# A change to a kernel

A Trainium2 kernel in Tile for eight cores. Each change is traced through the code before it is run; then its result is given, and at the end why.

## The inputs

From the reference program:

~~~python
D_MODEL = 1024
BATCH = 1
SEQ = 1024
DEPTH = 1
ATT_HEADS = 8
ATT_HEAD_DIM = 64
ATT_WIDTH = ATT_HEADS * ATT_HEAD_DIM
Q_BLOCK = 128
CONV_WIDTH = 512
CONV_TAPS = 31
SC_WIDTH = 512
SC_TAPS = 3
N_BRANCH = 3
_IN_SIZES = (ATT_WIDTH, ATT_WIDTH, ATT_WIDTH, ATT_HEADS,
             CONV_WIDTH, CONV_WIDTH, SC_WIDTH, SC_WIDTH, SC_WIDTH)
IN_COLS = sum(_IN_SIZES)
IN_SPLITS = [sum(_IN_SIZES[:i + 1]) for i in range(len(_IN_SIZES) - 1)]
N_EXPERTS = 32
N_GROUPS = 8
EXPERTS_PER_GROUP = N_EXPERTS // N_GROUPS
TOP_K = 2
EXPERT_FF = 512
DISPATCH_BLOCK = 256
DEEPNORM_ALPHA = (2 * DEPTH) ** 0.25
DEEPNORM_BETA = (8 * DEPTH) ** -0.25
LN_EPS = 1e-5
kernel_name = "fox_conformer_shortconv_grouped_moe_deepnorm"
_drawn_inputs = setup_float32
def setup_float32(seed: int = 0) -> dict:
    key = jax.random.key(0)
    ks = jax.random.split(key, 24)
    f32 = jnp.float32
    L, D = DEPTH, D_MODEL
    nrm = lambda k, shape: jax.random.normal(k, shape, f32)
    x = nrm(ks[0], (BATCH, SEQ, D))
    w_in = nrm(ks[1], (L, D, IN_COLS)) * D ** -0.5
    b_forget = 3.0 + 0.1 * nrm(ks[2], (L, ATT_HEADS))
    conv_w = nrm(ks[3], (L, CONV_TAPS, CONV_WIDTH)) * CONV_TAPS ** -0.5
    conv_b = 0.02 * nrm(ks[4], (L, CONV_WIDTH))
    conv_ln_g = 1.0 + 0.02 * nrm(ks[5], (L, CONV_WIDTH))
    conv_ln_b = 0.02 * nrm(ks[6], (L, CONV_WIDTH))
    sc_w = nrm(ks[7], (L, SC_TAPS, SC_WIDTH)) * SC_TAPS ** -0.5
    w_branch = nrm(ks[8], (L, N_BRANCH, ATT_WIDTH, D)) * (ATT_WIDTH ** -0.5 * DEEPNORM_BETA)
    w_gate = nrm(ks[9], (L, N_BRANCH, D, D)) * D ** -0.5
    b_gate = 0.02 * nrm(ks[10], (L, N_BRANCH, D))
    w_out = nrm(ks[11], (L, D, D)) * (D ** -0.5 * DEEPNORM_BETA)
    ln1_g = 1.0 + 0.02 * nrm(ks[12], (L, D))
    ln1_b = 0.02 * nrm(ks[13], (L, D))
    w_up = nrm(ks[14], (L, N_EXPERTS, D, 2 * EXPERT_FF)) * D ** -0.5
    w_down = nrm(ks[15], (L, N_EXPERTS, EXPERT_FF, D)) * (EXPERT_FF ** -0.5 * DEEPNORM_BETA)
    ln2_g = 1.0 + 0.02 * nrm(ks[16], (L, D))
    ln2_b = 0.02 * nrm(ks[17], (L, D))
    w_router = nrm(ks[18], (D, N_EXPERTS)) * D ** -0.5
    b_router = 0.01 * nrm(ks[19], (N_EXPERTS,))
    return {"x": x, "w_in": w_in, "b_forget": b_forget, "conv_w": conv_w,
            "conv_b": conv_b, "conv_ln_g": conv_ln_g, "conv_ln_b": conv_ln_b,
            "sc_w": sc_w, "w_branch": w_branch, "w_gate": w_gate, "b_gate": b_gate,
            "w_out": w_out, "ln1_g": ln1_g, "ln1_b": ln1_b, "w_up": w_up,
            "w_down": w_down, "ln2_g": ln2_g, "ln2_b": ln2_b,
            "w_router": w_router, "b_router": b_router}
def setup_float32(seed=0):
    import zlib
    import numpy as np
    out = dict(_drawn_inputs(seed))
    spreads = {}
    factors = {'b_forget': 34.808,
     'conv_b': 3.859,
     'conv_ln_g': 4.329,
     'conv_ln_b': 7.729,
     'b_gate': 5.446,
     'ln2_g': 8.203,
     'ln2_b': 8.23}
    for name, (base, spread) in spreads.items():
        noise = np.random.default_rng([zlib.crc32(name.encode()), seed]).standard_normal(out[name].shape)
        drawn = base * np.exp(spread * noise) if base else spread * noise
        out[name] = __import__('jax').numpy.asarray(drawn.astype(out[name].dtype))
    for name, factor in factors.items():
        out[name] = (out[name] * factor).astype(out[name].dtype)
    return out
def setup_inputs():
    return {k: jnp.asarray(v).astype(jnp.bfloat16) for k, v in setup_float32(0).items()}
~~~

## The kernel

This version passes the check below. Parts that the changes do not touch are left out, as marked.

~~~python
import concourse.bass as bass
import concourse.tile as tile
from concourse import mybir
BF = mybir.dt.bfloat16
F16 = mybir.dt.float16
F32 = mybir.dt.float32
AF = mybir.ActivationFunctionType
ALU = mybir.AluOpType
AX = mybir.AxisListType
A8 = ("core_a", "core_b", "hbm")
G = [list(range(8))]
ALPHA = 2.0 ** 0.25
# ... lines 13 to 18 stand in the diff
        "w_down": (None, A8, None, None),
        "w_gate": (None, None, None, A8),
        "b_gate": (None, None, A8),
        "conv_w": (None, None, A8),
        "conv_b": (None, A8),
        "sc_w": (None, None, A8),
        "b_forget": (None, A8),
    }
def kernel(tc, ins, outs):
    nc = tc.nc
    V, S, PE, GP, SY = nc.vector, nc.scalar, nc.tensor, nc.gpsimd, nc.sync
    pid = nc.sync.partition_id()
    with tc.sbuf_pool(name="big", bufs=1) as big, tc.sbuf_pool(name="sb", bufs=1) as sb, tc.psum_pool(name="pw", bufs=2) as pw, tc.psum_pool(name="pn", bufs=4) as pn, tc.sbuf_pool(name="tmp", bufs=2) as tp:
        def wide():
            return pw.tile([128, 1024], F32, name="wide", tag="wide")
# ... lines 34 to 98 stand in the diff
        GP.affine_select(ident[:], ones[:], pattern=[[-1, 128]], compare_op=ALU.is_equal, fill=0.0, base=0, channel_multiplier=1)
        nident = sb.tile([128, 128], BF, name="nident")
# ... lines 101 to 106 stand in the diff
        GP.affine_select(tris[:], ones[:], pattern=[[1, 128]], compare_op=ALU.is_gt, fill=0.0, base=0, channel_multiplier=-1)
        zero = sb.tile([128, 128], BF, name="zero")
        GP.memset(zero[:], 0.0)
        mS = sb.tile([128, 128], BF, name="mS")
        GP.affine_select(mS[:], zero[:], pattern=[[-1, 128]], compare_op=ALU.is_ge, fill=NEG, base=0, channel_multiplier=1)
        mT = sb.tile([128, 128], BF, name="mT")
        GP.affine_select(mT[:], zero[:], pattern=[[1, 128]], compare_op=ALU.is_ge, fill=NEG, base=0, channel_multiplier=-1)
        o512 = sb.tile([128, 128], BF, name="o512")
        GP.memset(o512[:], 1.0 / 512.0)
        rvc = sb.tile([31, 33], BF, name="rvc")
        GP.affine_select(rvc[:], ones[0:31, 0:33], pattern=[[1, 33]], compare_op=ALU.is_equal, fill=0.0, base=-31, channel_multiplier=1)
        rvs = sb.tile([3, 5], BF, name="rvs")
        GP.affine_select(rvs[:], ones[0:3, 0:5], pattern=[[1, 5]], compare_op=ALU.is_equal, fill=0.0, base=-3, channel_multiplier=1)
        io = sb.tile([128, 384], F32, name="io")
        GP.iota(io[:], pattern=[[1, 384]], base=0, channel_multiplier=0, allow_small_or_imprecise_dtypes=True)
        iob = sb.tile([128, 128], BF, name="iob")
        GP.iota(iob[:], pattern=[[1, 128]], base=0, channel_multiplier=0, allow_small_or_imprecise_dtypes=True)
        g8 = sb.tile([128, 8], F32, name="g8")
        GP.iota(g8[:], pattern=[[1, 8]], base=0, channel_multiplier=0, allow_small_or_imprecise_dtypes=True)
        r8 = sb.tile([128, 8], F32, name="r8")
# ... lines 127 to 170 stand in the diff
            V.tensor_copy(kT[0:64, h * 512:(h + 1) * 512], p[64:128, :])
        for h in range(2):
            p = narrow()
            pv = p[:, 0:260].rearrange("p (t c) -> p t c", t=4)
            for t in range(4):
                for k in range(8):
                    PE.matmul(pv[:, t], lhsT=xT[:, k, (4 * h + t) * 128:(4 * h + t + 1) * 128], rhs=wz[:, k, 448:513], start=(k == 0), stop=(k == 7))
            S.copy(vaug[:, 4 * h:4 * h + 4, 0:64], pv[:, :, 0:64])
            V.tensor_scalar(fz[:, 4 * h:4 * h + 4], pv[:, :, 64], bfb[:, 0:1], None, ALU.add)
        fa = sb.tile([128, 8], F32, name="fa")
        V.scalar_tensor_tensor(out=fa[:], in0=fz[:], scalar=-1.0, in1=fz[:], op0=ALU.mult, op1=ALU.max)
        fe = sb.tile([128, 8], F32, name="fe")
        S.activation(fe[:], fa[:], AF.Exp, scale=-1.0)
        fl = sb.tile([128, 8], F32, name="fl")
        S.activation(fl[:], fe[:], AF.Ln, bias=1.0)
        ls = sb.tile([128, 8], F32, name="ls")
        V.scalar_tensor_tensor(out=ls[:], in0=fz[:], scalar=0.0, in1=fl[:], op0=ALU.min, op1=ALU.subtract)
        cp = narrow()
        PE.matmul(cp[:, 0:8], lhsT=trif[:], rhs=ls[:], start=True, stop=False)
        for t in range(7):
            PE.matmul(cp[:, t + 1:8], lhsT=onesf[:], rhs=ls[:, t:t + 1].to_broadcast([128, 7 - t]), start=False, stop=(t == 6))
        nc3 = sb.tile([128, 8, 3], BF, name="nc3")
        cr = sb.tile([128, 8], F32, name="cr")
        cr2 = sb.tile([128, 8], F32, name="cr2")
        V.tensor_scalar(nc3[:, :, 0], cp[:, 0:8], -1.0, None, ALU.mult)
        V.scalar_tensor_tensor(out=cr[:], in0=cp[:, 0:8], scalar=-1.0, in1=nc3[:, :, 0], op0=ALU.mult, op1=ALU.subtract)
        V.tensor_copy(nc3[:, :, 1], cr[:])
        V.tensor_tensor(cr2[:], cr[:], nc3[:, :, 1], op=ALU.subtract)
        V.tensor_copy(nc3[:, :, 2], cr2[:])
        crow = wide()
# ... lines 201 to 210 stand in the diff
        for h in range(2):
            p = narrow()
            proj(128, 128, h, p[:])
            th = tp.tile([64, 512], F32, name="th", tag="t2k", bufs=3)
# ... lines 215 to 236 stand in the diff
            scc = tp.tile([64, 512], F32, name="scc", tag="t2k", bufs=3)
            S.copy(scc[:], p[64:128, :])
            for q in range(2):
                V.tensor_tensor(t2[q * 64:(q + 1) * 64, 1 + 256 * h:257 + 256 * h], p[0:64, q::2], scc[:, q::2], op=ALU.mult)
            p2 = narrow()
            proj(384, 64, h, p2[0:64, :])
            S.copy(scb[:, h * 512:(h + 1) * 512], p2[0:64, :])
# ... lines 244 to 256 stand in the diff
                sp = wide()
                n = (qt + 1) * 128
                for c0 in range(0, n, 512):
                    c1 = min(n, c0 + 512)
                    last = c1 == n
                    PE.matmul(sp[:, c0:c1], lhsT=qT[0:67, qt * 128:(qt + 1) * 128], rhs=kT[0:67, c0:c1], start=True, stop=not last)
                    if last:
                        PE.matmul(sp[:, n - 128:n], lhsT=ident[:], rhs=mS[:], start=False, stop=True)
                V.tensor_reduce(out=mcol[:, qt:qt + 1], in_=sp[:, 0:n], axis=AX.X, op=ALU.max)
                PE.matmul(mrow[96:97, (qt % 4) * 128:(qt % 4 + 1) * 128], lhsT=mcol[:, qt:qt + 1], rhs=nident[:], start=True, stop=True)
            V.tensor_copy(qT[96:97, h * 512:(h + 1) * 512], mrow[96:97, :])
            op = narrow()
            nk = 4 * h + 4
            for kt in range(nk):
                lo = max(0, kt * 128 - h * 512)
                sp = narrow()
                diag = kt >= 4 * h
                PE.matmul(sp[:, lo:512], lhsT=kT[0:97, kt * 128:(kt + 1) * 128], rhs=qT[0:97, h * 512 + lo:(h + 1) * 512], start=True, stop=not diag)
                if diag:
                    PE.matmul(sp[:, lo:lo + 128], lhsT=ident[:], rhs=mT[:], start=False, stop=True)
                pt = tp.tile([128, 512], F16, name="pt", bufs=3)
                S.activation(pt[:, lo:512], sp[:, lo:512], AF.Exp)
                PE.matmul(op[:, lo:512], lhsT=vaug[:, kt], rhs=pt[:, lo:512], start=(kt == 0), stop=(kt == nk - 1))
            rl = tp.tile([64, 512], F32, name="rl", tag="t2k", bufs=3)
# ... lines 281 to 286 stand in the diff
        for n in range(3):
            for h in range(2):
                p = narrow()
                for k in range(8):
# ... lines 291 to 299 stand in the diff
        V.tensor_scalar(clf[:], clb[:], 0.5, None, ALU.mult)
# ... lines 301 to 398 stand in the diff
        V.tensor_tensor(ge[:], ej, ei, op=ALU.is_ge)
        V.tensor_tensor(ge[:], ge[:], gt[:], op=ALU.subtract)
        V.tensor_tensor(ge[:], ge[:], L44[:].unsqueeze(1).to_broadcast([128, 8, 4, 4]), op=ALU.mult)
        V.tensor_tensor(ge[:], ge[:], gt[:], op=ALU.add)
        rk = small([128, 8, 4], "rk")
        V.tensor_reduce(out=rk[:], in_=ge[:], axis=AX.X, op=ALU.add)
        es = small([128, 8, 4], "es")
        V.scalar_tensor_tensor(out=es[:], in0=rk[:], scalar=1.5, in1=e[:], op0=ALU.is_lt, op1=ALU.mult)
        sg = small([128, 8], "sg")
        V.tensor_reduce(out=sg[:], in_=es[:], axis=AX.X, op=ALU.add)
        sm = small([128, 1], "sm")
        V.tensor_reduce(out=sm[:], in_=sg[:], axis=AX.X, op=ALU.max)
        oi = small([128, 8], "oi")
        V.scalar_tensor_tensor(out=oi[:], in0=sg[:], scalar=sm[:, 0:1], in1=r8[:], op0=ALU.is_equal, op1=ALU.mult)
        om = small([128, 1], "om")
        V.tensor_reduce(out=om[:], in_=oi[:], axis=AX.X, op=ALU.max)
        oh = small([128, 8], "oh")
        V.tensor_scalar(oh[:], oi[:], om[:, 0:1], None, ALU.is_equal)
        ohb = small([128, 8], "ohb", BF)
# ... lines 418 to 423 left out
        V.tensor_reduce(out=pos[:], in_=tmp8[:], axis=AX.X, op=ALU.add)
# ... lines 425 to 428 left out
        f2 = small([128, 1], "f2")
        V.tensor_scalar(f2[:], pos[:], 31.5, None, ALU.is_gt)
        V.tensor_tensor(f1[:], f1[:], f2[:], op=ALU.add)
        sid = small([128, 1], "sid")
        V.scalar_tensor_tensor(out=sid[:], in0=f1[:], scalar=112.0, in1=pos[:], op0=ALU.mult, op1=ALU.add)
        V.tensor_tensor(sid[:], sid[:], gid16[:], op=ALU.add)
        rsm = small([128, 1], "rsm")
        V.reciprocal(rsm[:], sm[:])
        wsel = small([128, 8, 4], "wsel")
        V.tensor_tensor(wsel[:], es[:], oh[:].unsqueeze(2).to_broadcast([128, 8, 4]), op=ALU.mult)
        w4 = small([128, 4], "w4")
        V.tensor_reduce(out=w4[:], in_=wsel[:].rearrange("p g j -> p j g"), axis=AX.X, op=ALU.add)
        V.tensor_scalar(w4[:], w4[:], rsm[:, 0:1], None, ALU.mult)
        x1w = small([128, 8], "x1w", BF)
        V.tensor_copy(x1w[:, 0:4], w4[:])
        V.tensor_tensor(x1w[:, 4:8], w4[:], x1w[:, 0:4], op=ALU.subtract)
        P = sb.tile([128, NF * 128], BF, name="P")
        V.tensor_scalar(P[:], io[:], sid[:, 0:1], None, ALU.is_equal)
        PT = sb.tile([128, NF, 128], BF, name="PT")
        ptp = narrow(BF, 1024)
# ... lines 449 to 472 stand in the diff
        epv = ep[:, 0:NF * 4].rearrange("p (f j) -> p f j", f=NF)
        PE.matmul(epv, lhsT=tris[:], rhs=mk[:], start=True, stop=False)
        for f in range(NF - 1):
            PE.matmul(epv[:, f + 1:NF, :], lhsT=ones[:], rhs=mk[:, f:f + 1, :].to_broadcast([128, NF - 1 - f, 4]), start=False, stop=(f == NF - 2))
        epos = small([128, NF, 4], "epos")
        V.scalar_tensor_tensor(out=epos[:], in0=epv, scalar=1.0, in1=mk[:], op0=ALU.add, op1=ALU.mult)
        V.tensor_scalar(epos[:], epos[:], -1.0, None, ALU.add)
        Sel = big.tile([128, NF, 4, C], BF, name="Sel", offset=143872)
        SelW = big.tile([128, NF, 4, C], BF, name="SelW", offset=146944)
        for f in range(NF):
            for j in range(4):
                V.tensor_scalar(Sel[:, f, j], iob[:], epos[:, f, j:j + 1], None, ALU.is_equal)
        for f in range(NF):
            for j in range(4):
                GP.tensor_scalar(SelW[:, f, j], Sel[:, f, j], wv[:, f, j:j + 1], None, ALU.mult)
        xg = big.tile([128, 8, 4 * C], BF, name="xg", offset=106752)
        for k in range(8):
            p = narrow()
            for f in range(NF):
                PE.matmul(p[:], lhsT=xr[:, f, k * 128:(k + 1) * 128], rhs=Sel[:, f].rearrange("p j c -> p (j c)"), start=(f == 0), stop=(f == NF - 1))
# ... lines 493 to 497 left out
        for f in range(NF):
            pt = narrow(BF, 1024)
# ... lines 500 to 503 left out
        for j in range(4):
# ... lines 505 to 509 left out
            for ft in range(4):
                for k in range(8):
                    PE.matmul(pav[:, ft], lhsT=wu[j][:, k, ft * 128:(ft + 1) * 128], rhs=xg[:, k, j * C:(j + 1) * C], start=(k == 0), stop=(k == 7))
            sl = tp.tile([128, 512], F32, name="sl", tag="t2k", bufs=3)
            S.activation(sl[:], pg[:], AF.Silu)
            hT = tp.tile([128, 4, C], BF, name="hT")
            V.tensor_tensor(hT[:].rearrange("p a c -> p (a c)"), sl[:], pa[:], op=ALU.mult)
            p = wide()
            for h in range(2):
                for ft in range(4):
                    PE.matmul(p[:, h * 512:(h + 1) * 512], lhsT=hT[:, ft], rhs=wd[j][:, ft, h * 512:(h + 1) * 512], start=(ft == 0), stop=(ft == 3))
            S.copy(yj[j][:, 0:512], p[:, 0:512])
            V.tensor_copy(yj[j][:, 512:1024], p[:, 512:1024])
        ys = big.tile([128, NF, 1024], BF, name="ys", offset=137728)
        for f in range(NF):
            p = wide()
            for h in range(2):
                for j in range(4):
                    PE.matmul(p[:, h * 512:(h + 1) * 512], lhsT=MT[:, j, f], rhs=yj[j][:, h * 512:(h + 1) * 512], start=(j == 0), stop=(j == 3))
# ... lines 529 to 543 stand in the diff
            cc.wait_inc(cc.sems[0], inc, acquire=[oa[:]])
        for t in range(8):
            (SY if t % 2 == 0 else S).dma_start(out=outs[0][0, t * 128:(t + 1) * 128, :], in_=oa[:, t])
~~~

## The check

Each version is built for the chip and then run in the instruction-level simulator with its race detector on. The run must end, and the outputs must be finite and agree with the reference within bounds. A version can fail by a data race, a semaphore race, a deadlock, NaN or inf, wrong values, a read of memory that it has not written, or a refusal by the build. The simulator fills memory that was never written with NaN and refuses most reads of bytes that still belong to an earlier tile. Tile gives a tile its slot at its first write; tiles of one tag take their slots in the order in which the code first writes them, while other ready work may be reordered; a deadlock over slots is found when the kernel is built.

## Change 1, to the kernel above

~~~diff
--- before.py
+++ after.py
@@ -13,6 +13,7 @@
 EPS = 1e-5
 NF = 3
 NEG = -1e30
+SYNC = mybir.DependencyInfo(mybir.DependencyClass.Sync, mybir.DependencyReason.DATA)
 def input_shard_spec():
     return {
         "w_up": (None, A8, None, None),
@@ -34,65 +35,81 @@
         def narrow(dt=F32, n=512):
             return pn.tile([128, n], dt, name="nar", tag="nar")
         wz = big.tile([128, 8, 513], BF, name="wz", offset=65536)
-        xn = big.tile([128, 8, 1024], BF, name="xn", offset=49152)
+        xn = [big.tile([128, 4, 1024], BF, name=f"xn{i}", offset=49152 + 8192 * i) for i in range(2)]
         def ldw(c0, off, n=64):
             return SY.dma_start(out=wz[:, :, c0:c0 + n], in_=ins["w_in"][0, :, bass.ds(off + pid * n, n)].rearrange("(p k) c -> p k c", k=8))
         x = ins["x"]
+        def ldx(t):
+            S.dma_start(out=xn[t // 4][:, t % 4], in_=x[0, t * 128:(t + 1) * 128, :])
+        cw = sb.tile([31, 64], BF, name="cw")
+        sw = sb.tile([3, 64], BF, name="sw")
+        cbb = sb.tile([128, 1], BF, name="cbb")
+        bfb = sb.tile([128, 1], BF, name="bfb")
+        bgb = sb.tile([128, 3], BF, name="bgb")
+        wg = big.tile([128, 3, 8, 128], BF, name="wg", offset=131328)
         for t in range(4):
-            S.dma_start(out=xn[:, t], in_=x[0, t * 128:(t + 1) * 128, :])
+            ldx(t)
         ldw(0, 0)
         ldw(64, 512)
+        for t in range(4, 8):
+            ldx(t)
         ldw(448, 1024)
         ldw(512, 1536, 1)
-        for t in range(4, 8):
-            S.dma_start(out=xn[:, t], in_=x[0, t * 128:(t + 1) * 128, :])
         ldw(128, 1544)
         ldw(192, 2056)
+        S.dma_start(out=bfb[:], in_=ins["b_forget"][0:1, 0:1].to_broadcast([128, 1]))
+        S.dma_start(out=cw[:], in_=ins["conv_w"][0])
+        S.dma_start(out=sw[:], in_=ins["sc_w"][0])
+        S.dma_start(out=cbb[0:64], in_=ins["conv_b"][0, :].rearrange("(p o) -> p o", o=1))
+        S.dma_start(out=cbb[64:128], in_=ins["conv_b"][0, :].rearrange("(p o) -> p o", o=1))
+        S.dma_start(out=bgb[:], in_=ins["b_gate"][0].rearrange("n p -> p n"))
         ldw(256, 3080)
         ldw(320, 3592)
         ldw(384, 2568)
-        cw = sb.tile([31, 64], BF, name="cw")
-        S.dma_start(out=cw[:], in_=ins["conv_w"][0])
-        sw = sb.tile([3, 64], BF, name="sw")
-        S.dma_start(out=sw[:], in_=ins["sc_w"][0])
-        cbb = sb.tile([128, 1], BF, name="cbb")
-        S.dma_start(out=cbb[0:64], in_=ins["conv_b"][0, :].rearrange("(p o) -> p o", o=1))
-        S.dma_start(out=cbb[64:128], in_=ins["conv_b"][0, :].rearrange("(p o) -> p o", o=1))
-        bfb = sb.tile([128, 1], BF, name="bfb")
-        S.dma_start(out=bfb[:], in_=ins["b_forget"][0:1, 0:1].to_broadcast([128, 1]))
-        bgb = sb.tile([128, 3], BF, name="bgb")
-        S.dma_start(out=bgb[:], in_=ins["b_gate"][0].rearrange("n p -> p n"))
+        for n in range(3):
+            SY.dma_start(out=wg[:, n], in_=ins["w_gate"][0, n].rearrange("(p k) c -> p k c", k=8))
         cgb = sb.tile([128, 4], BF, name="cgb")
-        S.dma_start(out=cgb[:], in_=ins["conv_ln_g"][0, :].rearrange("(k p) -> p k", p=128))
+        SY.dma_start(out=cgb[:], in_=ins["conv_ln_g"][0, :].rearrange("(k p) -> p k", p=128))
         clb = sb.tile([128, 4], BF, name="clb")
-        S.dma_start(out=clb[:], in_=ins["conv_ln_b"][0, :].rearrange("(k p) -> p k", p=128))
-        wg = big.tile([128, 3, 8, 128], BF, name="wg", offset=131328)
-        for n in range(3):
-            S.dma_start(out=wg[:, n], in_=ins["w_gate"][0, n].rearrange("(p k) c -> p k c", k=8))
+        SY.dma_start(out=clb[:], in_=ins["conv_ln_b"][0, :].rearrange("(k p) -> p k", p=128))
+        chain = []
+        def paced(out, in_, after=None):
+            d = SY.dma_start(out=out, in_=in_)
+            if after is not None:
+                tc.add_manual_dep(d.ins, after.ins.name, SYNC, reason="pace")
+            if len(chain) >= 3:
+                tc.add_manual_dep(d.ins, chain[-3].ins.name, SYNC, reason="pace")
+            chain.append(d)
+            return d
         wb = big.tile([128, 3, 4, 1024], BF, name="wb", offset=106752)
         for n in (1, 2, 0):
-            SY.dma_start(out=wb[:, n], in_=ins["w_branch"][0, n].rearrange("(k p) c -> p k c", p=128))
+            for i in range(2):
+                paced(wb[:, n, 2 * i:2 * i + 2], ins["w_branch"][0, n, 256 * i:256 * i + 256].rearrange("(k p) c -> p k c", p=128))
         wo = big.tile([128, 8, 1024], BF, name="wo", offset=90368)
-        for i in range(2):
-            SY.dma_start(out=wo[:, 4 * i:4 * i + 4], in_=ins["w_out"][0, 512 * i:512 * i + 512].rearrange("(k p) c -> p k c", p=128))
+        for i in range(4):
+            paced(wo[:, 2 * i:2 * i + 2], ins["w_out"][0, 256 * i:256 * i + 256].rearrange("(k p) c -> p k c", p=128))
         xo = sb.tile([128, 1024], BF, name="xo")
-        SY.dma_start(out=xo[:], in_=x[0, bass.ds(pid * 128, 128), :])
+        paced(xo[:], x[0, bass.ds(pid * 128, 128), :])
         lnv = {}
-        for nm in ("ln1_g", "ln1_b", "ln2_g", "ln2_b"):
+        for nm in ("ln1_g", "ln1_b"):
             t_ = sb.tile([128, 1024], BF, name=nm, tag="ln" + nm[-1])
             SY.dma_start(out=t_[:], in_=ins[nm][0:1, :].to_broadcast([128, 1024]))
             lnv[nm] = t_
+        gcb = sb.tile([128, 2, 8], BF, name="gcb")
+        for i, nm in enumerate(("ln1_g", "ln1_b")):
+            SY.dma_start(out=gcb[:, i], in_=ins[nm][0, :].rearrange("(k p) -> p k", p=128))
         wr = sb.tile([128, 8, 32], BF, name="wr")
         SY.dma_start(out=wr[:], in_=ins["w_router"][:, :].rearrange("(k p) e -> p k e", p=128))
         br_ = sb.tile([1, 32], BF, name="br_")
         SY.dma_start(out=br_[:], in_=ins["b_router"][:].rearrange("(o e) -> o e", o=1))
         wu, wd = {}, {}
-        def load_moe(j):
+        def load_moe(j, after=None):
             wu[j] = big.tile([128, 8, 1024], BF, name=f"wu{j}", offset=(0, 24576, 49152, 73984)[j])
             wd[j] = big.tile([128, 4, 1024], BF, name=f"wd{j}", offset=(16384, 40960, 65536, 90368)[j])
-            for hf in range(2):
-                SY.dma_start(out=wu[j][:, 4 * hf:4 * hf + 4], in_=ins["w_up"][0, j, 512 * hf:512 * hf + 512].rearrange("(k p) f -> p k f", p=128))
-            SY.dma_start(out=wd[j][:], in_=ins["w_down"][0, j].rearrange("(k p) f -> p k f", p=128))
+            for q in range(4):
+                paced(wu[j][:, 2 * q:2 * q + 2], ins["w_up"][0, j, 256 * q:256 * q + 256].rearrange("(k p) f -> p k f", p=128), after)
+            for q in range(2):
+                paced(wd[j][:, 2 * q:2 * q + 2], ins["w_down"][0, j, 256 * q:256 * q + 256].rearrange("(k p) f -> p k f", p=128), after)
         ones = sb.tile([128, 128], BF, name="ones")
         GP.memset(ones[:], 1.0)
         ident = sb.tile([128, 128], BF, name="ident")
@@ -101,6 +118,8 @@
         V.tensor_scalar(nident[:], ident[:], -1.0, None, ALU.mult)
         onesf = sb.tile([128, 128], F32, name="onesf")
         GP.memset(onesf[:], 1.0)
+        identf = sb.tile([128, 128], F32, name="identf")
+        GP.affine_select(identf[:], onesf[:], pattern=[[-1, 128]], compare_op=ALU.is_equal, fill=0.0, base=0, channel_multiplier=1)
         trif = sb.tile([128, 128], F32, name="trif")
         GP.affine_select(trif[:], onesf[:], pattern=[[1, 128]], compare_op=ALU.is_ge, fill=0.0, base=0, channel_multiplier=-1)
         tris = sb.tile([128, 128], BF, name="tris")
@@ -127,44 +146,42 @@
         GP.iota(r8[:], pattern=[[-1, 8]], base=8, channel_multiplier=0, allow_small_or_imprecise_dtypes=True)
         L44 = sb.tile([128, 4, 4], F32, name="L44")
         GP.affine_select(L44[:], onesf[:, 0:16].rearrange("p (a b) -> p a b", a=4), pattern=[[1, 4], [-1, 4]], compare_op=ALU.is_gt, fill=0.0, base=0, channel_multiplier=0)
-        mhalf = sb.tile([128, 128], F32, name="mhalf")
+        mhalf = sb.tile([128, 1], F32, name="mhalf")
         GP.memset(mhalf[:], -0.5)
         xT = big.tile([128, 8, 1024], BF, name="xT", offset=73984)
-        for t in range(8):
-            pt = narrow(BF, 1024)
-            ptv = pt[:].rearrange("p (k f) -> p k f", k=8)
-            for k in range(8):
-                PE.transpose(ptv[:, k], xn[:, t, k::8], ident[:])
-            if t % 2 == 0:
-                V.tensor_copy(xT[:, :, t * 128:(t + 1) * 128], ptv)
-            else:
-                S.copy(xT[:, :, t * 128:(t + 1) * 128], ptv)
-        def conv_mats(w, rv, n, name):
-            p = narrow()
-            PE.matmul(p[0:64, 0:n], lhsT=w[:], rhs=rv[:, 1:n + 1], start=True, stop=True)
-            PE.matmul(p[64:128, 0:n], lhsT=w[:], rhs=rv[:, 0:n], start=True, stop=True)
-            sc_ = sb.tile([128, n], BF, name=name + "s")
-            V.tensor_copy(sc_[:], p[:, 0:n])
-            L = sb.tile([128, n // 2, 2, 64], BF, name=name)
-            GP.tensor_tensor(L[:].rearrange("p m q c -> p (m q) c"), id2[:].unsqueeze(1).to_broadcast([128, n, 64]), sc_[:].unsqueeze(2).to_broadcast([128, n, 64]), op=ALU.mult)
-            return L
-        id2 = sb.tile([128, 64], BF, name="id2")
-        GP.tensor_tensor(id2[:], ident[:, 0:64], ident[:, 64:128], op=ALU.add)
-        Lc = conv_mats(cw, rvc, 32, "Lc")
-        Ls = conv_mats(sw, rvs, 4, "Ls")
+        def xtrans(h):
+            for t in range(4 * h, 4 * h + 4):
+                pt = narrow(BF, 1024)
+                ptv = pt[:].rearrange("p (k f) -> p k f", k=8)
+                for k in range(8):
+                    PE.transpose(ptv[:, k], xn[h][:, t % 4, k::8], ident[:])
+                if t % 2 == 0:
+                    V.tensor_copy(xT[:, :, t * 128:(t + 1) * 128], ptv)
+                else:
+                    S.copy(xT[:, :, t * 128:(t + 1) * 128], ptv)
+        xtrans(0)
         def proj(c0, m, h, out):
             for k in range(8):
                 PE.matmul(out, lhsT=wz[:, k, c0:c0 + m], rhs=xT[:, k, h * 512:(h + 1) * 512], start=(k == 0), stop=(k == 7))
-        qT = big.tile([128, 1024], BF, name="qT", offset=24576)
-        kT = big.tile([128, 1024], BF, name="kT", offset=26624)
+        def exchange(dst, src, pattern):
+            with tc.collective(replica_groups=G, shared_outs=[dst], sems=1) as cc:
+                inc = cc.remote_dma_broadcast_einops(dst, src, remote_sem=cc.sems[0], rearrange=pattern)
+                return cc.wait_inc(cc.sems[0], inc, acquire=[dst])
+        A2A = "R p S f -> S p R f"
+        def s8(t_):
+            return t_[:].rearrange("p (s f) -> p s f", s=8)
+        qT = big.tile([128, 1024], BF, name="qT", offset=49152)
+        kT = big.tile([128, 1024], BF, name="kT", offset=51200)
         GP.memset(qT[64:128, :], 0.0)
         GP.memset(kT[64:128, :], 0.0)
         GP.memset(qT[64:67, :], 1.0)
         GP.memset(kT[96:97, :], 1.0)
-        vaug = big.tile([128, 8, 128], BF, name="vaug", offset=28672)
+        vaug = big.tile([128, 8, 128], BF, name="vaug", offset=53248)
         GP.memset(vaug[:, :, 64:128], 1.0)
         fz = sb.tile([128, 8], F32, name="fz")
         for h in range(2):
+            if h == 1:
+                xtrans(1)
             p = narrow()
             proj(0, 128, h, p[:])
             S.activation(qT[0:64, h * 512:(h + 1) * 512], p[0:64, :], AF.Copy, scale=0.125)
@@ -201,10 +218,22 @@
         for t in range(8):
             PE.matmul(crow[64:67, t * 128:(t + 1) * 128], lhsT=nc3[:, t, :], rhs=ident[:], start=True, stop=True)
         V.tensor_copy(kT[64:67, :], crow[64:67, :])
-        load_moe(0)
-        u2 = big.tile([128, 527], BF, name="u2", offset=30720)
+        def conv_mats(w, rv, n, name):
+            p = narrow()
+            PE.matmul(p[0:64, 0:n], lhsT=w[:], rhs=rv[:, 1:n + 1], start=True, stop=True)
+            PE.matmul(p[64:128, 0:n], lhsT=w[:], rhs=rv[:, 0:n], start=True, stop=True)
+            sc_ = sb.tile([128, n], BF, name=name + "s")
+            V.tensor_copy(sc_[:], p[:, 0:n])
+            L = sb.tile([128, n // 2, 2, 64], BF, name=name, tag="LX" if n == 32 else "LS")
+            GP.tensor_tensor(L[:].rearrange("p m q c -> p (m q) c"), id2[:].unsqueeze(1).to_broadcast([128, n, 64]), sc_[:].unsqueeze(2).to_broadcast([128, n, 64]), op=ALU.mult)
+            return L
+        id2 = sb.tile([128, 64], BF, name="id2")
+        GP.tensor_tensor(id2[:], ident[:, 0:64], ident[:, 64:128], op=ALU.add)
+        Lc = conv_mats(cw, rvc, 32, "Lc")
+        Ls = conv_mats(sw, rvs, 4, "Ls")
+        u2 = big.tile([128, 527], BF, name="u2", offset=24576)
         GP.memset(u2[:, 0:15], 0.0)
-        t2 = big.tile([128, 513], BF, name="t2", offset=32000)
+        t2 = big.tile([128, 513], BF, name="t2", offset=26624)
         GP.memset(t2[:, 0:1], 0.0)
         cbf = sb.tile([128, 1], F32, name="cbf")
         V.tensor_copy(cbf[:], cbb[:])
@@ -215,22 +244,15 @@
             S.activation(th[:], p[64:128, :], AF.Tanh, scale=0.5)
             for q in range(2):
                 V.scalar_tensor_tensor(out=u2[q * 64:(q + 1) * 64, 15 + 256 * h:15 + 256 * h + 256], in0=th[:, q::2], scalar=1.0, in1=p[0:64, q::2], op0=ALU.add, op1=ALU.mult)
-        usend = big.tile([64, 1024], BF, name="usend", offset=37888)
+        usend = big.tile([64, 1024], BF, name="usend", offset=32768)
         cps = narrow()
         for m in range(16):
             PE.matmul(cps[:], lhsT=Lc[:, m].rearrange("p q c -> p (q c)"), rhs=u2[:, 15 - m:527 - m], start=(m == 0), stop=(m == 15))
         for q in range(2):
             S.activation(usend[:, q::2], cps[q * 64:(q + 1) * 64, :], AF.Identity, bias=cbf[q * 64:(q + 1) * 64, :], scale=0.5)
-        def exchange(dst, src, pattern):
-            with tc.collective(replica_groups=G, shared_outs=[dst], sems=1) as cc:
-                inc = cc.remote_dma_broadcast_einops(dst, src, remote_sem=cc.sems[0], rearrange=pattern)
-                cc.wait_inc(cc.sems[0], inc, acquire=[dst])
-        A2A = "R p S f -> S p R f"
-        def s8(t_):
-            return t_[:].rearrange("p (s f) -> p s f", s=8)
         urecv = big.tile([64, 8, 128], BF, name="urecv", offset=57344)
         exchange(urecv[:], s8(usend), A2A)
-        scb = big.tile([64, 1024], F32, name="scb", offset=33792)
+        scb = big.tile([64, 1024], F32, name="scb", offset=28672)
         for h in range(2):
             p = narrow()
             proj(256, 128, h, p[:])
@@ -244,13 +266,13 @@
         sps = narrow()
         for m in range(2):
             PE.matmul(sps[:], lhsT=Ls[:, m].rearrange("p q c -> p (q c)"), rhs=t2[:, 1 - m:513 - m], start=(m == 0), stop=(m == 1))
-        ssend = big.tile([64, 1024], BF, name="ssend", offset=39936)
+        ssend = big.tile([64, 1024], BF, name="ssend", offset=34816)
         for q in range(2):
             V.tensor_tensor(ssend[:, q::2], sps[q * 64:(q + 1) * 64, :], scb[:, q::2], op=ALU.mult)
         srecv = big.tile([64, 8, 128], BF, name="srecv", offset=59392)
         exchange(srecv[:], s8(ssend), A2A)
         mcol = sb.tile([128, 8], BF, name="mcol")
-        asend = big.tile([64, 1024], BF, name="asend", offset=41984)
+        asend = big.tile([64, 1024], BF, name="asend", offset=55296)
         for h in range(2):
             mrow = narrow()
             for qt in range(4 * h, 4 * h + 4):
@@ -281,6 +303,7 @@
             V.reciprocal(rl[:], op[64:128, :])
             V.tensor_tensor(asend[:, h * 512:(h + 1) * 512], op[0:64, :], rl[:], op=ALU.mult)
         arecv = big.tile([64, 8, 128], BF, name="arecv", offset=61440)
+        exchange(arecv[:], s8(asend), A2A)
         bgf = sb.tile([128, 3], F32, name="bgf")
         V.tensor_scalar(bgf[:], bgb[:], 0.5, None, ALU.mult)
         gsend = big.tile([128, 8, 3, 128], F16, name="gsend", offset=137728)
@@ -291,9 +314,28 @@
                     PE.matmul(p[:], lhsT=wg[:, n, k], rhs=xT[:, k, h * 512:(h + 1) * 512], start=(k == 0), stop=(k == 7))
                 S.activation(gsend[:, 4 * h:4 * h + 4, n, :], p[:].rearrange("p (s f) -> p s f", s=4), AF.Tanh, bias=bgf[:, n:n + 1], scale=0.5)
         grecv = big.tile([128, 8, 3, 128], F16, name="grecv", offset=143872)
-        exchange(grecv[:].rearrange("p s n f -> p s (n f)"), gsend[:].rearrange("p s n f -> p s (n f)"), A2A)
-        exchange(arecv[:], s8(asend), A2A)
+        gw = exchange(grecv[:].rearrange("p s n f -> p s (n f)"), gsend[:].rearrange("p s n f -> p s (n f)"), A2A)
+        load_moe(0)
         load_moe(1)
+        load_moe(2, gw)
+        gcf = sb.tile([128, 2, 8], F32, name="gcf")
+        GP.tensor_copy(gcf[:], gcb[:])
+        wrg = sb.tile([128, 8, 32], F32, name="wrg")
+        wrb = sb.tile([128, 8, 32], F32, name="wrb")
+        GP.tensor_tensor(wrg[:], wr[:], gcf[:, 0].unsqueeze(2).to_broadcast([128, 8, 32]), op=ALU.mult)
+        GP.tensor_tensor(wrb[:], wr[:], gcf[:, 1].unsqueeze(2).to_broadcast([128, 8, 32]), op=ALU.mult)
+        brf = sb.tile([1, 32], F32, name="brf")
+        GP.tensor_copy(brf[:], br_[:])
+        cpp = narrow()
+        for k in range(8):
+            PE.matmul(cpp[:, 0:32], lhsT=onesf[:], rhs=wrg[:, k], start=(k == 0), stop=(k == 7))
+        for k in range(8):
+            PE.matmul(cpp[:, 32:64], lhsT=onesf[:], rhs=wrb[:, k], start=(k == 0), stop=False)
+        PE.matmul(cpp[:, 32:64], lhsT=onesf[0:1, :], rhs=brf[:], start=False, stop=True)
+        cgB = sb.tile([128, 32], F32, name="cgB")
+        cbB = sb.tile([128, 32], F32, name="cbB")
+        V.tensor_copy(cgB[:], cpp[:, 0:32])
+        V.tensor_copy(cbB[:], cpp[:, 32:64])
         cgf = sb.tile([128, 4], F32, name="cgf")
         V.tensor_scalar(cgf[:], cgb[:], 0.5, None, ALU.mult)
         clf = sb.tile([128, 4], F32, name="clf")
@@ -301,98 +343,118 @@
         mp = narrow()
         for r in range(8):
             PE.matmul(mp[:, 0:128], lhsT=o512[0:64, :], rhs=urecv[:, r], start=(r == 0), stop=(r == 7))
-        xc = big.tile([128, 4, 128], F32, name="xc", offset=49152)
+        xc = big.tile([128, 4, 128], F32, name="xc", offset=65536)
         for q in range(2):
             V.tensor_tensor(xc[q * 64:(q + 1) * 64], urecv[:, q::2, :], mp[0:64, 0:128].unsqueeze(1).to_broadcast([64, 4, 128]), op=ALU.subtract)
         sq = sb.tile([128, 4, 128], BF, name="sq")
         S.activation(sq[:], xc[:], AF.Square)
         vp = narrow()
         for i in range(4):
-            PE.matmul(vp[:, 0:128], lhsT=o512[:], rhs=sq[:, i], start=(i == 0), stop=(i == 3))
-        ve = sb.tile([128, 128], F32, name="ve")
-        V.tensor_scalar(ve[:], vp[:, 0:128], EPS, None, ALU.add)
-        rs = sb.tile([128, 128], F32, name="rs")
+            PE.matmul(vp[:, 0:1], lhsT=sq[:, i], rhs=o512[:, 0:1], start=(i == 0), stop=(i == 3))
+        ve = sb.tile([128, 1], F32, name="ve")
+        V.tensor_scalar(ve[:], vp[:, 0:1], EPS, None, ALU.add)
+        rs = sb.tile([128, 1], F32, name="rs")
         GP.tensor_tensor(rs[:], ve[:], mhalf[:], op=ALU.pow)
-        xh = big.tile([128, 4, 128], F32, name="xh", offset=51200)
-        V.tensor_tensor(xh[:], xc[:], rs[:].unsqueeze(1).to_broadcast([128, 4, 128]), op=ALU.mult)
-        zc = big.tile([128, 4, 128], F32, name="zc", offset=53248)
+        dg = sb.tile([128, 128], F32, name="dg")
+        V.tensor_scalar(dg[:], identf[:], rs[:, 0:1], None, ALU.mult)
+        rp = narrow()
+        PE.matmul(rp[:, 0:128], lhsT=onesf[:], rhs=dg[:], start=True, stop=True)
+        xh = big.tile([128, 4, 128], F32, name="xh", offset=67584)
+        V.tensor_tensor(xh[:], xc[:], rp[:, 0:128].unsqueeze(1).to_broadcast([128, 4, 128]), op=ALU.mult)
+        zc = big.tile([128, 4, 128], F32, name="zc", offset=69632)
         for i in range(4):
             V.tensor_scalar(zc[:, i], xh[:, i], cgf[:, i:i + 1], clf[:, i:i + 1], ALU.mult, ALU.add)
-        tz = big.tile([128, 4, 128], F32, name="tz", offset=55296)
+        tz = big.tile([128, 4, 128], F32, name="tz", offset=71680)
         S.activation(tz[:], zc[:], AF.Tanh)
         brk = [sb.tile([128, 4, 128], BF, name=f"brk{n}") for n in range(3)]
         V.scalar_tensor_tensor(out=brk[1][:], in0=tz[:], scalar=1.0, in1=zc[:], op0=ALU.add, op1=ALU.mult)
         for n, r in ((2, srecv), (0, arecv)):
             for q in range(2):
                 V.tensor_copy(brk[n][q * 64:(q + 1) * 64], r[:, q::2, :])
+        mgb = sb.tile([128, 8, 128], BF, name="mgb", tag="ml")
         mg = sb.tile([128, 8, 128], F32, name="mg", tag="M4")
-        mgb = sb.tile([128, 8, 128], BF, name="mgb", tag="ml")
-        for i, n in enumerate((1, 2, 0)):
-            p = wide()
-            pv = p[:].rearrange("p (c f) -> p c f", c=8)
-            for ct in range(8):
-                for k in range(4):
-                    PE.matmul(pv[:, ct], lhsT=wb[:, n, k, ct * 128:(ct + 1) * 128], rhs=brk[n][:, k], start=(k == 0), stop=(k == 3))
-            if i == 0:
-                V.scalar_tensor_tensor(out=mg[:], in0=grecv[:, :, n, :], scalar=1.0, in1=pv, op0=ALU.add, op1=ALU.mult)
-            else:
-                tm = tp.tile([128, 8, 128], F32, name="tm", bufs=1)
-                V.scalar_tensor_tensor(out=tm[:], in0=grecv[:, :, n, :], scalar=1.0, in1=pv, op0=ALU.add, op1=ALU.mult)
-                if i == 1:
-                    GP.tensor_tensor(mg[:], mg[:], tm[:], op=ALU.add)
+        wp = wide()
+        w2 = wide()
+        parts = {1: [wp[:, 0:512], wp[:, 512:1024]], 2: [w2[:, 0:512], w2[:, 512:1024]], 0: [narrow()[:] for _ in range(2)]}
+        parts = {n: [q.rearrange("p (c f) -> p c f", c=4) for q in v] for n, v in parts.items()}
+        for n in (1, 2, 0):
+            for c in range(2):
+                for ct in range(4):
+                    c0 = (4 * c + ct) * 128
+                    for k in range(4):
+                        PE.matmul(parts[n][c][:, ct], lhsT=wb[:, n, k, c0:c0 + 128], rhs=brk[n][:, k], start=(k == 0), stop=(k == 3))
+        for n in (1, 2):
+            for c in range(2):
+                sl_ = slice(4 * c, 4 * c + 4)
+                if n == 1:
+                    V.scalar_tensor_tensor(out=mg[:, sl_], in0=grecv[:, sl_, n, :], scalar=1.0, in1=parts[n][c], op0=ALU.add, op1=ALU.mult)
                 else:
-                    V.tensor_tensor(mgb[:], mg[:], tm[:], op=ALU.add)
-        hp = wide()
-        for h in range(2):
-            for k in range(8):
-                PE.matmul(hp[:, h * 512:(h + 1) * 512], lhsT=mgb[:, k], rhs=wo[:, k, h * 512:(h + 1) * 512], start=(k == 0), stop=(k == 7))
-        load_moe(2)
-        load_moe(3)
-        def layer_norm(y, g, b, out, tag, eps):
-            st = sb.tile([128, 2, 6], F32, name="st" + tag)
+                    tm = tp.tile([128, 4, 128], F32, name="tm")
+                    V.scalar_tensor_tensor(out=tm[:], in0=grecv[:, sl_, n, :], scalar=1.0, in1=parts[n][c], op0=ALU.add, op1=ALU.mult)
+                    GP.tensor_tensor(mg[:, sl_], mg[:, sl_], tm[:], op=ALU.add)
+        for c in range(2):
+            sl_ = slice(4 * c, 4 * c + 4)
+            tm = tp.tile([128, 4, 128], F32, name="tm")
+            V.scalar_tensor_tensor(out=tm[:], in0=grecv[:, sl_, 0, :], scalar=1.0, in1=parts[0][c], op0=ALU.add, op1=ALU.mult)
+            V.tensor_tensor(mgb[:, sl_], mg[:, sl_], tm[:], op=ALU.add)
+        hp = [narrow() for _ in range(2)]
+        for c in range(2):
             for h in range(2):
-                V.bn_stats(st[:, h], y[:, h * 512:(h + 1) * 512])
+                for k in range(4 * c, 4 * c + 4):
+                    PE.matmul(hp[h][:], lhsT=mgb[:, k], rhs=wo[:, k, h * 512:(h + 1) * 512], start=(k == 0), stop=(k == 7))
+        def small(shape, name, dt=F32):
+            return sb.tile(shape, dt, name=name)
+        def stats(st, tag, eps):
             mv = sb.tile([128, 2], F32, name="mv" + tag)
             V.bn_aggr(mv[:], st[:].rearrange("p a b -> p (a b)"))
             ve_ = sb.tile([128, 1], F32, name="ve" + tag)
             V.tensor_scalar(ve_[:], mv[:, 1:2], eps, None, ALU.add)
             rs_ = sb.tile([128, 1], F32, name="rs" + tag)
-            GP.tensor_tensor(rs_[:], ve_[:], mhalf[:, 0:1], op=ALU.pow)
-            V.tensor_scalar(y, y, mv[:, 0:1], rs_[:, 0:1], ALU.subtract, ALU.mult)
-            V.tensor_tensor(y, y, g[:], op=ALU.mult)
-            V.tensor_tensor(out, y, b[:], op=ALU.add)
+            GP.tensor_tensor(rs_[:], ve_[:], mhalf[:], op=ALU.pow)
+            return mv, rs_
         y1 = sb.tile([128, 1024], F32, name="y1", tag="Y4")
-        V.scalar_tensor_tensor(out=y1[:], in0=xo[:], scalar=2.0 * ALPHA, in1=hp[:], op0=ALU.mult, op1=ALU.add)
-        x1 = sb.tile([128, 1024], F32, name="x1")
-        layer_norm(y1[:], lnv["ln1_g"], lnv["ln1_b"], x1[:], "a", 4.0 * EPS)
+        y1T = sb.tile([128, 8, 128], F32, name="y1T", tag="M4")
+        sta = sb.tile([128, 2, 6], F32, name="sta")
+        lp = narrow()
+        raw = lp[:, 0:32]
+        for h in range(2):
+            hs = slice(h * 512, (h + 1) * 512)
+            V.scalar_tensor_tensor(out=y1[:, hs], in0=xo[:, hs], scalar=2.0 * ALPHA, in1=hp[h][:], op0=ALU.mult, op1=ALU.add)
+            V.bn_stats(sta[:, h], y1[:, hs])
+            pt = narrow()
+            for k in range(4):
+                PE.transpose(pt[:, k * 128:(k + 1) * 128], y1[:, (4 * h + k) * 128:(4 * h + k + 1) * 128], identf[:])
+            S.copy(y1T[:, 4 * h:4 * h + 4], pt[:].rearrange("p (k f) -> p k f", k=4))
+            for k in range(4 * h, 4 * h + 4):
+                PE.matmul(raw, lhsT=y1T[:, k], rhs=wrg[:, k], start=(k == 0), stop=(k == 7))
+        mv1, rs1 = stats(sta, "a", 4.0 * EPS)
+        t32 = small([128, 32], "t32")
+        lgt = small([128, 32], "lgt")
+        nmu = small([128, 1], "nmu")
+        V.tensor_scalar(nmu[:], mv1[:, 0:1], -1.0, None, ALU.mult)
+        V.scalar_tensor_tensor(out=t32[:], in0=cgB[:], scalar=nmu[:, 0:1], in1=raw, op0=ALU.mult, op1=ALU.add)
+        V.scalar_tensor_tensor(out=lgt[:], in0=t32[:], scalar=rs1[:, 0:1], in1=cbB[:], op0=ALU.mult, op1=ALU.add)
+        lg = lgt[:]
+        x1 = sb.tile([128, 1024], F32, name="x1", tag="LX")
         x1h = sb.tile([128, 1024], BF, name="x1h")
-        S.copy(x1h[:], x1[:])
-        x1l = sb.tile([128, 1024], BF, name="x1l", tag="ml")
-        V.tensor_tensor(x1l[:], x1[:], x1h[:], op=ALU.subtract)
-        x1T = sb.tile([128, 2, 8, 128], BF, name="x1T", tag="M4")
-        for i, src in enumerate((x1h, x1l)):
-            pt = narrow(BF, 1024)
-            ptv = pt[:].rearrange("p (k f) -> p k f", k=8)
-            for k in range(8):
-                PE.transpose(ptv[:, k], src[:, k * 128:(k + 1) * 128], ident[:])
-            if i == 0:
-                S.copy(x1T[:, i], ptv)
-            else:
-                V.tensor_copy(x1T[:, i], ptv)
-        lp = narrow()
-        lg = lp[:, 0:32]
-        for i in range(2):
-            for k in range(8):
-                PE.matmul(lg, lhsT=x1T[:, i, k], rhs=wr[:, k], start=(i == 0 and k == 0), stop=False)
-        PE.matmul(lg, lhsT=ones[0:1, :], rhs=br_[:], start=False, stop=True)
-        def small(shape, name, dt=F32):
-            return sb.tile(shape, dt, name=name)
+        def x1_half(h):
+            hs = slice(h * 512, (h + 1) * 512)
+            u_ = tp.tile([128, 512], F32, name="u_", tag="t2k", bufs=3)
+            S.activation(u_[:], y1[:, hs], AF.Identity, bias=nmr[:, 0:1], scale=rs1[:, 0:1])
+            GP.tensor_tensor(u_[:], u_[:], lnv["ln1_g"][:, hs], op=ALU.mult)
+            GP.tensor_tensor(x1[:, hs], u_[:], lnv["ln1_b"][:, hs], op=ALU.add)
+            S.copy(x1h[:, hs], x1[:, hs])
+        nmr = small([128, 1], "nmr")
+        V.tensor_tensor(nmr[:], nmu[:], rs1[:], op=ALU.mult)
+        x1_half(0)
+        x1_half(1)
         nmx = small([128, 1], "nmx")
         V.tensor_reduce(out=nmx[:], in_=lg, axis=AX.X, op=ALU.max, negate=True)
         e = small([128, 8, 4], "e")
         S.activation(e[:].rearrange("p g j -> p (g j)"), lg, AF.Exp, bias=nmx[:, 0:1])
-        ej = e[:].unsqueeze(2).to_broadcast([128, 8, 4, 4])
-        ei = e[:].unsqueeze(3).to_broadcast([128, 8, 4, 4])
+        lg3 = lg.rearrange("p (g j) -> p g j", g=8)
+        ej = lg3.unsqueeze(2).to_broadcast([128, 8, 4, 4])
+        ei = lg3.unsqueeze(3).to_broadcast([128, 8, 4, 4])
         gt = small([128, 8, 4, 4], "gt")
         V.tensor_tensor(gt[:], ej, ei, op=ALU.is_gt)
         ge = small([128, 8, 4, 4], "ge")
@@ -449,24 +511,30 @@
         for f in range(NF):
             PE.transpose(ptp[:, f * 128:(f + 1) * 128], P[:, f * 128:(f + 1) * 128], ident[:])
         V.tensor_copy(PT[:].rearrange("p f t -> p (f t)"), ptp[:, 0:NF * 128])
-        XW = 1032
-        xs = big.tile([128, NF, XW], BF, name="xs", offset=123136)
+        ws = sb.tile([128, NF, 8], BF, name="ws")
+        p2 = narrow()
+        for f in range(NF):
+            PE.matmul(p2[:, 8 * f:8 * f + 8], lhsT=P[:, f * 128:(f + 1) * 128], rhs=x1w[:], start=True, stop=True)
+        V.tensor_copy(ws[:].rearrange("p f c -> p (f c)"), p2[:, 0:8 * NF])
+        wrv = sb.tile([128, NF, 8], BF, name="wrv")
+        SLOTS = "R (S p) f -> S (R p) f"
+        exchange(wrv[:].rearrange("p f c -> p (f c)"), ws[:].rearrange("p f c -> p (f c)"), SLOTS)
+        xs = big.tile([128, NF, 1024], BF, name="xs", offset=123136)
         for f in range(NF):
             p = wide()
-            p2 = narrow()
             for h in range(2):
                 PE.matmul(p[:, h * 512:(h + 1) * 512], lhsT=P[:, f * 128:(f + 1) * 128], rhs=x1h[:, h * 512:(h + 1) * 512], start=True, stop=True)
-            PE.matmul(p2[:, 0:8], lhsT=P[:, f * 128:(f + 1) * 128], rhs=x1w[:], start=True, stop=True)
-            if f % 2 == 0:
-                S.copy(xs[:, f, 0:1024], p[:])
-            else:
-                V.tensor_copy(xs[:, f, 0:1024], p[:])
-            V.tensor_copy(xs[:, f, 1024:1032], p2[:, 0:8])
-        xr = big.tile([128, NF, XW], BF, name="xr", offset=131328)
-        exchange(xr[:].rearrange("p f c -> p (f c)"), xs[:].rearrange("p f c -> p (f c)"), "R (S p) f -> S (R p) f")
+            S.copy(xs[:, f, 0:512], p[:, 0:512])
+            V.tensor_copy(xs[:, f, 512:1024], p[:, 512:1024])
+        xr = big.tile([128, NF, 1024], BF, name="xr", offset=131328)
+        xw = exchange(xr[:].rearrange("p f c -> p (f c)"), xs[:].rearrange("p f c -> p (f c)"), SLOTS)
+        for nm in ("ln2_g", "ln2_b"):
+            lnv[nm] = sb.tile([128, 1024], BF, name=nm, tag="ln" + nm[-1])
+            paced(lnv[nm][:], ins[nm][0:1, :].to_broadcast([128, 1024]), xw)
+        load_moe(3, xw)
         C = 128
         wv = small([128, NF, 4], "wv")
-        V.tensor_tensor(wv[:], xr[:, :, 1024:1028], xr[:, :, 1028:1032], op=ALU.add)
+        V.tensor_tensor(wv[:], wrv[:, :, 0:4], wrv[:, :, 4:8], op=ALU.add)
         mk = small([128, NF, 4], "mk", BF)
         V.tensor_scalar(mk[:], wv[:], 0.0, None, ALU.is_gt)
         ep = narrow()
@@ -529,15 +597,22 @@
             S.copy(ys[:, f, 0:512], p[:, 0:512])
             V.tensor_copy(ys[:, f, 512:1024], p[:, 512:1024])
         yr = big.tile([128, NF, 1024], BF, name="yr", offset=98560)
-        exchange(yr[:].rearrange("p f c -> p (f c)"), ys[:].rearrange("p f c -> p (f c)"), "R (S p) f -> S (R p) f")
-        fp = wide()
-        for h in range(2):
+        exchange(yr[:].rearrange("p f c -> p (f c)"), ys[:].rearrange("p f c -> p (f c)"), SLOTS)
+        fp = [narrow() for _ in range(2)]
+        y2 = sb.tile([128, 1024], F32, name="y2", tag="Y4")
+        stb = sb.tile([128, 2, 6], F32, name="stb")
+        for h in range(2):
+            hs = slice(h * 512, (h + 1) * 512)
             for f in range(NF):
-                PE.matmul(fp[:, h * 512:(h + 1) * 512], lhsT=PT[:, f], rhs=yr[:, f, h * 512:(h + 1) * 512], start=(f == 0), stop=(f == NF - 1))
-        y2 = sb.tile([128, 1024], F32, name="y2", tag="Y4")
-        V.scalar_tensor_tensor(out=y2[:], in0=x1[:], scalar=ALPHA, in1=fp[:], op0=ALU.mult, op1=ALU.add)
+                PE.matmul(fp[h][:], lhsT=PT[:, f], rhs=yr[:, f, hs], start=(f == 0), stop=(f == NF - 1))
+            V.scalar_tensor_tensor(out=y2[:, hs], in0=x1[:, hs], scalar=ALPHA, in1=fp[h][:], op0=ALU.mult, op1=ALU.add)
+            V.bn_stats(stb[:, h], y2[:, hs])
+        mv2, rs2 = stats(stb, "b", EPS)
         ob = big.tile([128, 1024], BF, name="ob", offset=104704)
-        layer_norm(y2[:], lnv["ln2_g"], lnv["ln2_b"], ob[:], "b", EPS)
+        for h in range(2):
+            hs = slice(h * 512, (h + 1) * 512)
+            V.scalar_tensor_tensor(out=y2[:, hs], in0=y2[:, hs], scalar=mv2[:, 0:1], in1=lnv["ln2_g"][:, hs], op0=ALU.subtract, op1=ALU.mult)
+            V.scalar_tensor_tensor(out=ob[:, hs], in0=y2[:, hs], scalar=rs2[:, 0:1], in1=lnv["ln2_b"][:, hs], op0=ALU.mult, op1=ALU.add)
         oa = big.tile([128, 8, 1024], BF, name="oa", offset=0)
         with tc.collective(replica_groups=G, shared_outs=[oa[:]], sems=1) as cc:
             inc = cc.remote_dma_broadcast_einops(oa[:], ob[:], remote_sem=cc.sems[0], repeat="R p f -> S p R f")
~~~

### Trace

1. Hunks in order.
 - `SYNC` constant added.
 - `xn` becomes two 8192-byte tiles at 49152 and 57344; small loads reordered, some moved to SY.
 - `paced` adds manual dependencies three DMAs back.
 - `wb`, `wo`, `wu`, `wd` load in smaller pieces; `ln2_*` loads move late; `gcb` is new.
 - `identf` added, `mhalf` is [128,1].
 - `xtrans` split by half; `conv_mats` moved, with tags `LX`/`LS`.
 - `qT`, `kT`, `vaug`, `asend` move into 49152–57344; `u2`, `t2`, `scb`, `usend`, `ssend` move to 24576–36864.
 - The `arecv` exchange goes ahead of the gates; `load_moe(0..2)` follow the gate exchange.
 - `wrg`, `wrb`, `cgB`, `cbB` fold the first norm into the router.
 - `xc`, `xh`, `zc`, `tz` move to 65536–73728; the variance becomes a column.
 - The merge uses two wide and two narrow PSUM tiles; `hp` and `fp` become two narrows each.
 - Router runs on `y1T`; `x1` takes tag `LX`; `ws`/`wrv` get their own exchange; the last norm is fused.

2. Are the split loads complete? `wu[j][:, 2 * q:2 * q + 2]` for q=0,1,3 covers k=0..1, 2..3, 6..7 from rows 0, 256, 768, each 256 rows as two k of 128. `wd` has two pieces for k=0..3, `wo` four for k=0..7, `wb` two per n for k=0..3. Every k is written once, with the row order kept.

3. Does `xtrans(1)` come in time? At h=0, `proj` reads `xT[:, k, 0:512]`, written by `xtrans(0)` for t=0..3. At h=1 the call precedes `proj(0, 128, 1, ...)`, which reads 512:1024. The first write to `qT` at 49152 waits for `xn[0]` (49152–57344), whose readers are the `xtrans(0)` transposes alone. `urecv`, `srecv`, `arecv` (57344–63488) fall in `xn[1]`, finished by `xtrans(1)`. No reader of `xn` stands behind a writer that needs its space.

4. Can a `wu1` load take 24576–40960 before its temporaries? `u2` and `t2` have `GP.memset` first writes with no input, while `wu1` piece 0 stands behind 17 paced DMAs. `usend` is written from `cps` while `t2` still waits for `sps`; `scb` is written in the same loop that fills `t2`; `ssend` is written from `scb`. If Scalar lagged, `t2` could in principle be released before `scb` is placed, but the h=1 copy into `scc`, which `t2` needs, follows the h=0 copy into `scb` in code order on Scalar. The lifetimes overlap on the plausible schedules.

5. `load_moe(2, gw)` is traced before the readers of `urecv`, and `wd2` (65536–73728) before `xc`, `xh`, `zc`, `tz` are first written there. Does `wd2` take the space first, leaving `xc` waiting on a weight whose readers depend on `xc`? `wd2` piece 0 depends, through `chain[-3]`, on `wu2` piece 1. `wu2` (49152–65536) overlaps `urecv`, so it waits for both `V.tensor_tensor(xc[...], urecv[:, q::2, :], ...)`. By then `xc` holds its slot. `xc` lives until `xh` is written, `xh` until all four `zc` writes, and `zc` until `brk[1]`, which also reads `tz`. One of the four is live throughout, so `wd2` goes in only after `brk[1]`. The pacing edge closes the cycle that the code order suggests.

6. Could `wu2` itself get in ahead of `arecv` or `srecv`? `asend` (55296–57344) lives until its exchange, which writes `arecv`. The gate PSUM tiles are first written after all attention narrows, and `wu2` also waits on `gw`. `ssend` holds nothing there, but `sps` precedes attention under `nar`, and `urecv` itself stays live until after `mp`. `srecv` is placed long before. No gap is visible.

7. What if `wait_inc` returns nothing? `gw` would be None, and `if after is not None` skips the edge; the slot argument of step 5 does not use `gw`. That it returns an object with `.ins` is not shown; the name passed follows the documented argument order, and the edges point backward only. `wu3` (73984–90368) lies over `xT`, last read by the gates; `wd3` over the first half of `wo`, last read by `hp`. Both are after `wd2` in the chain. `ln2_g` reuses tag `lng` after the two `x1_half` reads of `ln1_g`.

8. PSUM slots: do four narrows suffice? First-write order is `cpp`, `mp`, `vp`, `rp`, two `parts[0]`, `hp[0]`, `hp[1]`, then `pt`, `lp`, `pt`. `hp` c=0 needs only `parts[0][0]` evacuated into `mgb`; c=1 needs the other. With both `hp` live, `pt` and `lp` take the two remaining slots, and the second `pt` takes that of the first or of `hp[0]`, read by then. `parts[1]` and `parts[2]` are the two wides. No cycle.

9. Accumulation bits: `start=True` clears a whole bank on the written quadrants, as the Trainium skill's PSUM page states. In `cpp`, columns 0:32 are complete before the second start; `parts` finishes k=0..3 before the next `ct`. `hp[0]` and `hp[1]` interleave, but in separate banks. `raw` accumulates k=0..7 in `lp`, with the transposes in `pt`. The three `p2` writes into columns 0:8, 8:16, 16:24 are single matmuls. No open group is cleared.

10. Variance: `lhsT=sq[:, i]`, `rhs=o512[:, 0:1]` gives token t on partition t, summed over i=0..3 with weight 1/512. `dg` places rs[t] on the diagonal; `onesf.T @ dg` returns rs[t] in column t of all partitions, the layout `xh` needs. `xh` and the merge have one PSUM tensor input each, within the limit of that page.

11. Router: `raw` is the sum of y·g·w. With c_g = Σg·w and c_b = Σb·w + br, `lgt` = rs·(raw − mu·c_g) + c_b, the logits of the normalised row. `gcb` and `wr` share "(k p)" with `y1T`. All matmul operands there are fp32 on both sides. `lgt` is written before `e` and `lg3`; ranks on logits equal ranks on their exponentials. `t32` reads PSUM once. Precision rises over the bf16 pair.

12. `x1_half` uses `nmr` at call time, after `nmr` is written; it gives rs·y − mu·rs, then g and b. GpSimd touches SBUF only. `x1` follows `Lc` in `LX`, both 4096 bytes, `Lc` finished in `cps`. `wrv` is fully written by eight 16-partition shares before `wv` reads it. The final pair gives (y−mu)·g·rs + b. Sb-pool growth (`identf`, `wrg`, `wrb`, `dg`) is below the savings in `x1`, `ve`, `rs`, `mhalf`.

13. Forecast: a pass is expected. The riskiest access is the `wd2` load over `xc`..`tz`, closed by `tc.add_manual_dep(d.ins, chain[-3].ins.name, SYNC, reason="pace")` with `wu2` lying on `urecv`. Should it fail, a slot deadlock at build is the likeliest way, ahead of a refusal over the wait's returned object.

Verdict before the run: it passes the check (chance of passing: 79 in 100).

### Result

The version deadlocked.

~~~text
concourse.bass_interp.DeadlockException: Deadlock detected!
Tile wu2_781 (needed by I-783, InstDMACopy from kernel.py::77) is waiting for a slot of tag 'offset=49152 bytes=16384 bufs=1 align_bytes=32' of pool 'big' (bufs=1); live tiles on the bytes of that tag's free slots: urecv_502.
If tiles on the same bytes must be live at the same time, give one of them other bytes, for example with offset= or a larger ring window.
Core 0, ins I-786, InstDMACopy from kernel.py::77 deadlocked waiting for instruction I-783, InstDMACopy from kernel.py::77 to complete in instruction I-786
Core 0, ins I-787, InstDMACopy from kernel.py::77 deadlocked waiting for instruction I-784, InstDMACopy from kernel.py::77 to complete in instruction I-787
Core 0, ins I-833, InstTensorTensor from kernel.py::348 deadlocked waiting for instruction I-787, InstDMACopy from kernel.py::77 to start in instruction I-833
Core 0, ins I-834, InstTensorTensor from kernel.py::348 deadlocked waiting for instruction I-833, InstTensorTensor from kernel.py::348 to start in instruction I-834
Core 0, ins I-836, InstActivation from kernel.py::350 deadlocked waiting for instruction I-833, InstTensorTensor from kernel.py::348 to complete in instruction I-836
Core 0, ins I-836, InstActivation from kernel.py::350 deadlocked waiting for instruction I-834, InstTensorTensor from kernel.py::348 to complete in instruction I-836
Core 0, ins I-838, InstMatmult from kernel.py::353 deadlocked waiting for instruction I-836, InstActivation from kernel.py::350 to complete in instruction I-838
Core 0, ins I-839, InstMatmult from kernel.py::353 deadlocked waiting for instruction I-836, InstActivation from kernel.py::350 to complete in instruction I-839
Core 0, ins I-839, InstMatmult from kernel.py::353 deadlocked waiting for instruction I-838, InstMatmult
~~~

## Trying a fix

I-783, the first `wu2` piece, waits for `urecv` (at 57344) to leave the bytes of `wu2` (49152–65536). I-787, two pieces past I-785, is the first `wd2` piece, paced behind I-784. I-833 writes `xc` from `urecv` and waits for I-787 to start. Tile keeps the first writes of overlapping offset tiles in program order, so `xc` at 65536 must follow the `wd2` load and its last use. The ring is `wu2`, `urecv`'s reader, `xc`, `wd2`, `wu2`. The line `load_moe(2, gw)`, traced before `mp` and `xc`, set it off; the message is cut at its end. It is enough that both tiles are first written after every use of what they cover, among them `xc`, `xh`, `zc`, `tz`, `urecv`, `srecv`, `arecv`. The `brk` copies end those uses, so the call can stand after them. `load_moe(0)`, `load_moe(1)` and `load_moe(3, xw)` already follow theirs.

~~~diff
--- before.py
+++ after.py
@@ -318,5 +318,4 @@
         load_moe(0)
         load_moe(1)
-        load_moe(2, gw)
         gcf = sb.tile([128, 2, 8], F32, name="gcf")
         GP.tensor_copy(gcf[:], gcb[:])
@@ -372,4 +371,5 @@
             for q in range(2):
                 V.tensor_copy(brk[n][q * 64:(q + 1) * 64], r[:, q::2, :])
+        load_moe(2, gw)
         mgb = sb.tile([128, 8, 128], BF, name="mgb", tag="ml")
         mg = sb.tile([128, 8, 128], F32, name="mg", tag="M4")
~~~

`xc` to `tz` now follow only `wz` on their bytes, and `wu2` and `wd2` come after every reader of the tiles they cover. The paced order of the loads stays the same, with `wu2` after `wd1` and before `ln2_g`, and no space total changes. The remaining risk is a fault hidden by the build deadlock: the manual dependencies on `gw` and `xw`, the extra `wrv` exchange, or numerical error in the folded router. A pass is the likelier outcome. Chance of passing: 77 in 100.

The patched version passed the check.

The run confirms that the moved call ends the deadlock and leaves nothing that the check objects to; the patched version was not run on a chip. The patch cures the fault. It gives up no valid overlap: `wu2` and `wd2` lie on bytes whose last uses are the `brk` writes, so neither could load sooner. A later place, before the `ln2_g` load, would keep the paced order too.

## Why change 1 failed

The rule that decides the case is that Tile keeps the first writes of overlapping tiles placed by offset in program order, under different tags too, each waiting for the last use of those written earlier on its bytes.

Before the change `load_moe(2)` stood behind the `hp` matmuls. That place protected `xc`, then at 49152 inside the bytes of `wu2`, and would have protected it at its new offset as well.

On a chip. The build stops while the instructions are being ordered, so no program exists and nothing reaches a chip.

The trace in hindsight. Step 5 went wrong. It asked the right question and closed it with "By then `xc` holds its slot", assuming that the later-coded `xc` may go first while `wd2` waits. Its sentence "The pacing edge closes the cycle that the code order suggests" is reversed: that edge is a link of the cycle. Taking it out would not be a cure: `wd2` would keep its earlier turn on the bytes, and `xc` would wait for MoE readers that depend on `xc` (not run).

Setting the place of `load_moe(2, gw)` beside `offset=65536` of `xc` would have shown it.

Step 4 argued from timing as well, in "The lifetimes overlap on the plausible schedules". `wu1` is kept out on every schedule, because `u2`, `t2`, `usend`, `scb` and `ssend` are all first written before it in the code. Step 6 likewise argued from timing, though its conclusion holds: `srecv` and `arecv` are first written before `wu2` in the code. Step 7's "the edges point backward only" is true of the manual dependencies, but it leaves out the wait of `wu2` on readers of `urecv` that stand later in the code. Step 13 names the faulty access as its riskiest and closes it with the same edge, though its fallback, a slot deadlock at build, is what happened. The patched version moves the call and leaves the edge in place.

To carry over. When a weight load at a fixed offset moves earlier in the code, or another tile moves onto its bytes, list every tile on its bytes that is first written after the load. If the load cannot start until such a tile is written, whether through the freeing of its own space or through another load that it is paced behind, or if the readers of the loaded weight depend on such a tile, the build deadlocks, and a pacing dependency does not let the later tile go first.
